# A change to a kernel

A Trainium2 kernel in raw Bass. Each change is traced through the code before it is run; then its result is given, and at the end why.

## The inputs

From the reference program:

~~~python
D_MODEL = 1024
BATCH = 1
SEQ = 1024
DEPTH = 1
N_HEADS_ATTN = 8
N_KV_HEADS = 2
GQA_GROUP = N_HEADS_ATTN // N_KV_HEADS
HEAD_DIM = 64
D_ATTN = N_HEADS_ATTN * HEAD_DIM
D_KV = N_KV_HEADS * HEAD_DIM
N_CONV_GROUPS = 8
D_CONV = D_MODEL - D_ATTN
CONV_WIDTH = 3
CMP_BLOCK = 32
CMP_STRIDE = 16
CMP_HIDDEN = 2 * HEAD_DIM
SEL_BLOCK = 64
SEL_TOPK = 16
WINDOW = 512
Q_CHUNK = 64
D_FF = 2816
FFN_CONV_WIDTH = 3
EPS = 1e-6
NEG = -1e30
BIG = 1e30
PROJ_WIDTHS = [D_ATTN] + [D_KV] * 6 + [3 * N_HEADS_ATTN] + [D_CONV] * 3
W_IN_COLS = sum(PROJ_WIDTHS)
kernel_name = "hymba_nsa_shortconv_convffn"
_drawn_inputs = setup_inputs
def setup_inputs(seed: int = 0) -> dict:
    key = jax.random.key(seed)
    ks = jax.random.split(key, 24)
    nrm = lambda k, shape, s: jax.random.normal(k, shape, jnp.float32) * s
    gain = lambda k, shape: 1.0 + 0.02 * jax.random.normal(k, shape, jnp.float32)
    L = DEPTH
    return {
        "x": nrm(ks[0], (BATCH, SEQ, D_MODEL), 1.0),
        "norm_mix_g": gain(ks[1], (L, D_MODEL)),
        "w_in": nrm(ks[2], (L, D_MODEL, W_IN_COLS), D_MODEL ** -0.5),
        "pos_ck": nrm(ks[3], (L, CMP_BLOCK, HEAD_DIM), 0.1),
        "w_ck1": nrm(ks[4], (L, CMP_BLOCK * HEAD_DIM, CMP_HIDDEN), (CMP_BLOCK * HEAD_DIM) ** -0.5),
        "w_ck2": nrm(ks[5], (L, CMP_HIDDEN, HEAD_DIM), CMP_HIDDEN ** -0.5),
        "pos_cv": nrm(ks[6], (L, CMP_BLOCK, HEAD_DIM), 0.1),
        "w_cv1": nrm(ks[7], (L, CMP_BLOCK * HEAD_DIM, CMP_HIDDEN), (CMP_BLOCK * HEAD_DIM) ** -0.5),
        "w_cv2": nrm(ks[8], (L, CMP_HIDDEN, HEAD_DIM), CMP_HIDDEN ** -0.5),
        "conv_mix_w": nrm(ks[9], (L, CONV_WIDTH, D_CONV), CONV_WIDTH ** -0.5),
        "norm_out_attn_g": gain(ks[10], (L, D_ATTN)),
        "norm_out_conv_g": gain(ks[11], (L, D_CONV)),
        "w_out": nrm(ks[12], (L, D_ATTN + D_CONV, D_MODEL), (D_ATTN + D_CONV) ** -0.5),
        "norm_ffn_g": gain(ks[13], (L, D_MODEL)),
        "w_gate": nrm(ks[14], (L, D_MODEL, D_FF), D_MODEL ** -0.5),
        "w_up": nrm(ks[15], (L, D_MODEL, D_FF), D_MODEL ** -0.5),
        "ffn_conv_w": nrm(ks[16], (L, FFN_CONV_WIDTH, D_FF), FFN_CONV_WIDTH ** -0.5),
        "ffn_conv_b": nrm(ks[17], (L, D_FF), 0.01),
        "w_down": nrm(ks[18], (L, D_FF, D_MODEL), D_FF ** -0.5),
        "norm_final_g": gain(ks[19], (D_MODEL,)),
    }
def setup_inputs(seed=0):
    import zlib
    import numpy as np
    out = dict(_drawn_inputs(seed))
    spreads = {}
    factors = {'pos_ck': 8.0,
     'norm_out_attn_g': 14.555,
     'norm_out_conv_g': 14.884,
     'norm_ffn_g': 4.824,
     'ffn_conv_b': 28.11,
     'norm_final_g': 8.034}
    for name, (base, spread) in spreads.items():
        noise = np.random.default_rng([zlib.crc32(name.encode()), seed]).standard_normal(out[name].shape)
        drawn = base * np.exp(spread * noise) if base else spread * noise
        out[name] = __import__('jax').numpy.asarray(drawn.astype(out[name].dtype))
    for name, factor in factors.items():
        out[name] = (out[name] * factor).astype(out[name].dtype)
    return out
~~~

## The kernel

This version passes the check below. Parts that the changes do not touch are left out, as marked.

~~~python
import numpy as np
import concourse.bass as bass
from concourse import mybir
from contextlib import ExitStack
F32 = mybir.dt.float32
F32R = mybir.dt.float32r
BF16 = mybir.dt.bfloat16
ALU = mybir.AluOpType
ACT = mybir.ActivationFunctionType
AX = mybir.AxisListType
P = 128
D = 1024
T = 1024
KT = D // P
TT = T // P
BANK = 512
HALVES = T // BANK
HEADS, KV, DH = 8, 2, 64
GROUP = HEADS // KV
# ... lines 20 to 22 left out
NCMP = (T - CMP_BLOCK) // CMP_STRIDE + 1
CW = 64
# ... lines 25 to 28 left out
CONV_T = 4
EPS = 1e-6
NEG = -1e30
AR = 10
MR = 6
N_CONV = 3 * CONV_T
N_QKV = HEADS * DH // P + 3 * KV + 1
N_IN = N_CONV + N_QKV
N_OUT = D // P
OUT0 = N_IN
FFN0 = OUT0 + N_OUT
N_UNITS = FFN0 + 3 * FT
RING = 3
P_GMIX, P_GOUT, P_GFFN, P_GFIN = 0, 8, 16, 24
# ... lines 43 to 50 left out
M_ID, M_DIAG, M_EDGE, M_CMP = 0, GROUP * P, (GROUP + 1) * P, (GROUP + 2) * P
NMASK = M_CMP + TT * P
class Steps:
    def __init__(self, eng, sem):
        self.eng, self.sem, self.base, self.local, self.stack = eng, sem, 0, 0, []
    def add(self, ins):
        ins.then_inc(self.sem, 1)
        self.local += 1
    def settle(self):
        self.eng.wait_ge(self.sem, self.base + self.local)
# ... lines 61 to 63 left out
        self.base, self.local = start + per * i, 0
# ... lines 65 to 67 left out
        self.base, self.local = start, per * trips
def key_tiles(i):
    return [(0, j) for j in range(i + 1)] + [(1, j) for j in range(max(0, i - WT), i + 1)] + [(2, 0)]
STEPS = [(i, br, j) for i in range(TT) for br, j in key_tiles(i)]
NS = len(STEPS)
def hybrid_layer(nc, xT, w_units, w_cmp1, w_cmp2, params_d, consts_d, masks_d, alibi_q, alibi_k, outT):
    with ExitStack() as ctx:
        def sb(name, shape, dt=F32):
            return ctx.enter_context(nc.sbuf_tensor(name, shape, dt))
        def sem(name):
            return ctx.enter_context(nc.semaphore(name))
        params = sb("params", [P, NPAR])
        consts = sb("consts", [P, NCON])
        masks = sb("masks", [P, NMASK], BF16)
        w2c = sb("w2c", [P, 2, DH])
        raw = sb("raw", [P, RING, 1024])
        wh = sb("wh", [P, RING, 1024], F32R)
        wl = sb("wl", [P, RING, 1024], F32R)
        F1 = sb("F1", [P, 15, 1024])
# ... lines 87 to 93 stand in the diff
        hidc = sb("hidc", [P, 2, CW])
        posb = sb("posb", [P, 2])
        PS = ctx.enter_context(nc.psum_tensor("PS", [P, 8, BANK], F32))
        def par(c, n=1):
            return params[:, c:c + n] if isinstance(c, int) else params[:, bass.ds(c, n)]
        ident = consts[:, C_ID:C_ID + P]
        ones = consts[:, C_ONE:C_ONE + P]
        def pair(p):
            return PS[:, 2 * p:2 * p + 2, :].rearrange("p a b -> p (a b)")
        Q0, GATE, KV0, Y0, X1 = 0, 4, 5, 11, 5
        U_S, CU_S, CT_S, SQ_S, ACCY = 5, 6, 7, 8, 9
        RF = R1[:, :, :].rearrange("p a b -> p (a b)")
        KCMP, KSEL, KWIN, KEYS = 64, P, P + T, P + 2 * T
# ... lines 107 to 110 left out
        QA = piece(GROUP * T).rearrange("p (i h q) -> p i h q", h=GROUP, q=P)
        QB = piece(GROUP * T).rearrange("p (i h q) -> p i h q", h=GROUP, q=P)
        KA, KB = piece(KEYS), piece(KEYS)
        NV, VW = 2 * TT + 1, DH + 2
        VH = piece(NV * VW).rearrange("p (j d) -> p j d", d=VW)
        VL = piece(NV * VW).rearrange("p (j d) -> p j d", d=VW)
        MH, ML = piece(P), piece(P)
        EB, PTH, PTL = ([buf[:, b // 2, 512 * (b % 2):512 * (b % 2 + 1)] for b in range(4)] for buf in (raw, wh, wl))
        OT = [PBm[:, :, :].rearrange("p a b -> p (a b)")[0:DH + 1, 512 * br:512 * (br + 1)] for br in range(3)]
        RB = PBm[:, :, :].rearrange("p a b -> p (a b)")[:, 0:1024]
# ... lines 121 to 126 stand in the diff
        masks_in = sem("masks_in")
        x_in, aq_in = [sem(f"x_in{k}") for k in range(KT)], sem("aq_in")
        x1_in, out_done = sem("x1_in"), sem("out_done")
        unit_in = [sem(f"unit_in{s}") for s in range(RING)]
        unit_hi, unit_lo, unit_done = sem("unit_hi"), sem("unit_lo"), sem("unit_done")
        dve_step = sem("dve_step")
        sq_ready, acc_ready = sem("sq_ready"), sem("acc_ready")
        ss_ready, ss_read, rt_ready, diag_ready, rb_ready = (sem("ss_ready"), sem("ss_read"), sem("rt_ready"),
                                                             sem("diag_ready"), sem("rb_ready"))
        h_ready, h_hi_ready, h_lo_ready = sem("h_ready"), sem("h_hi_ready"), sem("h_lo_ready")
        v_copied, clear_ready, acc_clear = sem("v_copied"), sem("clear_ready"), sem("acc_clear")
# ... lines 138 to 142 left out
        pos_ready, posb_ready = sem("pos_ready"), sem("posb_ready")
# ... lines 144 to 152 left out
        o_scaled, o_pair, o_ready = sem("o_scaled"), sem("o_pair"), sem("o_ready")
        osq_ready, on_ready, ot_ready, ma_hi, ma_lo = (sem("osq_ready"), sem("on_ready"), sem("ot_ready"),
                                                       sem("ma_hi"), sem("ma_lo"))
# ... lines 156 to 163 left out
        def norm_sums(acc):
            for t in range(TT):
                last = nc.tensor.matmul(PS[:, 6, t:t + 1], acc[:, t * P:(t + 1) * P], ones[:, 0:1],
                                        start=True, stop=True)
            last.then_inc(ss_ready, 1)
        def norm_spread(pe, m):
            pe.wait_ge(diag_ready, m + 1)
            for h in range(HALVES):
                last = nc.tensor.matmul(PS[:, 6 + h, :], ones, RB[:, h * BANK:(h + 1) * BANK],
                                        start=True, stop=True)
            last.then_inc(rb_ready, 1)
        def norm_act(act, m):
            act.wait_ge(ss_read, m + 1 + (m > 1))
            nc.scalar.activation(small[:, 8:16], small[:, 0:8], ACT.Sqrt).then_inc(rt_ready, 1)
        def norm_dve(dve, steps, m, width):
            dve.wait_ge(ss_ready, m + 1)
# ... lines 180 to 183 left out
            nc.vector.tensor_tensor(RB.rearrange("p (t q) -> p t q", t=TT),
                                    ident.rearrange("p (o q) -> p o q", o=1).broadcast_to([P, TT, P]),
                                    small[:, 24:32].rearrange("p (t o) -> p t o", o=1).broadcast_to([P, TT, P]),
                                    ALU.mult).then_inc(diag_ready, 1)
# ... lines 188 to 196 left out
        def load(sp, base, coef, i, k):
            slot, held, n = at(base, coef, i, k)
            sp.wait_ge(unit_lo, n - RING + 1)
            src = w_units[n] if isinstance(n, int) else w_units[bass.ds(n, 1), :, :].rearrange("o p n -> (o p) n")
            sp.dma_start(raw[:, slot, :], src).then_inc(unit_in[slot], 16)
        def split_hi(act, base, coef, i, k, free=False):
            slot, held, n = at(base, coef, i, k)
            act.wait_ge(unit_in[slot], 16 * held)
            if not free and (not isinstance(n, int) or n >= RING):
                act.wait_ge(unit_done, n - RING + 1)
            nc.scalar.activation(wh[:, slot, :], raw[:, slot, :], ACT.Copy).then_inc(unit_hi, 1)
        def split_lo(dve, base, coef, i, k, free=False):
            slot, held, n = at(base, coef, i, k)
            dve.wait_ge(unit_hi, n + 1)
            if not free and (not isinstance(n, int) or n >= RING):
# ... lines 212 to 236 stand in the diff
        CMP_IN_B = [BANK + (P if i >= WT else 0) for i in range(TT)]
        ENDS = [s + 1 for s in range(NS) if s + 1 == NS or STEPS[s + 1][:2] != STEPS[s][:2]]
        STEP_OF_TURN = [ENDS[3 * i + 2] + 2 for i in range(TT)]
        def act_at(par, e, part):
            return R2[:, 4 * par + 2 * e + part, :]
        T1 = [F1[:, 0, :], F1[:, 1, :]]
        SA = [F1[:, 2, :], F1[:, 3, :]]
# ... lines 244 to 248 left out
        def _(sp):
# ... lines 250 to 263 left out
            sp.wait_ge(mc_lo, CONV_T)
# ... lines 265 to 272 left out
            sp.wait_ge(k_hi, 2 * KV)
            sp.wait_ge(k_lo, 4 * KV)
            sp.wait_ge(v_copied, KV)
            sp.wait_ge(ck_ready, 4 * KV)
            sp.wait_ge(hid_ready, 2 * KV)
            for k in range(KT):
                sp.dma_start(F1[:, X1 + k, :], xT[k]).then_inc(x1_in, 16)
            sp.wait_ge(pt_lo, KV * NS)
# ... lines 281 to 283 left out
            with sp.Fori(0, (N_UNITS - 28) // 3) as i:
                for k in range(3):
                    load(sp, 27, 3, i, k)
            load(sp, N_UNITS - 1, 0, 0, 0)
            for k in range(KT):
                sp.wait_ge(out_ready, k + 1)
                sp.dma_start(outT[k], F1[:, X1 + k, :]).then_inc(out_done, 16)
            sp.wait_ge(out_done, 16 * KT)
# ... lines 292 to 302 stand in the diff
            pool.wait_ge(clear_ready, 4)
            nc.gpsimd.memset(f32(VH[:, :, DH:DH + 1]), 1.0).then_inc(clear_ready, 1)
            pool.dma_start(KB[DH:DH + AR + MR, :], alibi_k).then_inc(ak_in, 16)
            with pool.Fori(0, KV) as g:
                pool.dma_start(QB[DH:DH + AR, :, :, :].rearrange("r i h q -> r (i h q)"),
                               alibi_q[bass.ds(g, 1)].rearrange("o r n -> (o r) n")).then_inc(aq_in, 16)
                w = GROUP * DH
                for i in range(TT):
                    pool.wait_ge(o_scaled, TT * g + i + 1)
                    nc.gpsimd.tensor_tensor(OSUM[:, 0:w], OSUM[:, 0:w], OSUM[:, w:2 * w], ALU.add).then_inc(o_pair, 1)
                    pool.wait_ge(o_pair, TT * g + i + 1)
                    nc.gpsimd.tensor_tensor(F1[:, bass.ds(Q0 + 2 * g, 2), i * P:(i + 1) * P],
# ... lines 315 to 321 stand in the diff
                nc.gpsimd.tensor_tensor(h_lo(k), F1[:, k % 2, :], f32(h_hi(k)), ALU.subtract).then_inc(h_lo_ready, 1)
            nc.gpsimd.memset(ACC, 0.0).then_inc(acc_clear, 1)
        @block.scalar
        def _(act):
            for k in range(KT):
                act.wait_ge(x_in[k], 16)
                if k > 2:
                    act.wait_ge(acc_ready, k - 2)
                dst = F1[:, 10, :] if k == 0 else F1[:, 8 + k % 2, :]
# ... lines 331 to 341 stand in the diff
                nc.scalar.activation(F1[:, U_S, :], pair(0), ACT.Copy).then_inc(u_ready, 1)
                split_hi(act, 3, 3, i, 0)
                act.wait_ge(cu_ready, i + 1)
                nc.scalar.activation(F1[:, CT_S, :], F1[:, CU_S, :], ACT.Copy, scale=par(P_CONV + 3 * i + 2))\
                    .then_inc(tap_ready, 1)
                split_hi(act, 4, 3, i, 0)
                act.wait_ge(y_ready, i + 1)
                nc.scalar.activation(F1[:, SQ_S, :], F1[:, bass.ds(Y0 + i, 1), :].rearrange("p o t -> p (o t)"),
                                     ACT.Square).then_inc(ysq_ready, 1)
            def evac(base, coef, i, k, slot):
                _, _, n = at(base, coef, i, k)
                act.wait_ge(unit_done, n + 1)
                nc.scalar.activation(slot, pair(n_pair(base + k)), ACT.Copy).then_inc(qkv_ready, 1)
# ... lines 355 to 358 left out
            split_hi(act, 15, 0, 0, 0)
            evac(13, 0, 0, 0, F1[:, 1, :])
            for k in range(CONV_T):
                act.wait_ge(yn_ready, k + 1)
                nc.scalar.activation(R2[:, k, :], F1[:, Y0 + k, :], ACT.Copy).then_inc(mc_hi, 1)
            with act.Fori(0, 2) as i:
                for k in range(3):
                    split_hi(act, 16, 3, i, k)
                    evac(14, 3, i, k, F1[:, bass.ds(3 * i + k + 2, 1), :].rearrange("p o t -> p (o t)"))
            for n in range(20, 23):
                if n + 2 < 24:
                    split_hi(act, n + 2, 0, 0, 0)
                evac(n, 0, 0, 0, F1[:, n - 12, :])
# ... lines 372 to 381 stand in the diff
                    return F1[half * DH:(half + 1) * DH, bass.ds(KV0 + 3 * g + what, 1), :].rearrange("p o t -> p (o t)")
                def to_compress(dst, half):
                    nc.scalar.activation(dst[0:DH, :], kv_rows(2, half), ACT.Copy).then_inc(ck_ready, 1)
# ... lines 385 to 390 stand in the diff
                    rows = slice((h % 2) * DH, (h % 2 + 1) * DH)
                    src = F1[rows, bass.ds(Q0 + 2 * g + h // 2, 1), :].rearrange("p o (i q) -> p (o i) q", q=P)
                    for dst in (QA[rows, :, h, :], QB[0:DH, :, h, :]):
                        nc.scalar.activation(dst, src, ACT.Copy, scale=DH ** -0.5).then_inc(q_hi, 1)
                to_compress(CK, 0)
                for half in range(2):
                    nc.scalar.activation(KA[half * DH:(half + 1) * DH, KSEL + half * T:KSEL + (half + 1) * T], kv_rows(0, half),
                                         ACT.Copy).then_inc(k_hi, 1)
# ... lines 399 to 401 left out
                for rows in (slice(0, DH), slice(DH, P)):
                    nc.scalar.activation(KA[rows, KCMP:KCMP + NCMP], PS[0:DH, 6, P:P + NCMP], ACT.Copy)\
                        .then_inc(kc_hi, 1)
                for h in range(1, GROUP):
                    queries(h)
                nc.scalar.activation(RB, F1[:, bass.ds(KV0 + 3 * g + 1, 1), :].rearrange("p o t -> p (o t)"), ACT.Copy)\
                    .then_inc(v_copied, 1)
                to_compress(CV, 1)
                act.wait_ge(mt_ready, g + 1)
                nc.scalar.activation(MH[0:96, :], PS[0:96, 0, 0:P], ACT.Copy).then_inc(mt_hi, 1)
                act.wait_ge(vt_ready, g + 1)
                nc.scalar.activation(VH[:, 0:2 * TT, 0:DH].rearrange("p (b j) d -> p b j d", b=2),
                                     pair(2).rearrange("p (j b d) -> p b j d", b=2, d=DH), ACT.Copy).then_inc(v_hi, 1)
# ... lines 415 to 421 stand in the diff
                            act.wait_ge(pv_done, NS * g + s - 3)
                        nc.scalar.activation(PTH[s % 4], PS[:, s % 4, :], ACT.Exp).then_inc(pt_hi, 1)
                        nc.scalar.activation(EB[s % 4], PS[:, s % 4, :], ACT.Exp).then_inc(e_ready, 1)
                    if s - 2 in ENDS and ENDS.index(s - 2) % 3 == 1:
                        n = ENDS.index(s - 2)
                        act.wait_ge(pv_done, NS * g + s - 2)
# ... lines 428 to 443 stand in the diff
                d = n - OUT0
                act.wait_ge(x1_ready, d + 1)
                if not isinstance(d, int) or d:
# ... lines 447 to 453 stand in the diff
                for k in range(3):
                    residual_square(OUT0 + 2, 3, i, k)
            norm_act(act, 2)
            for k in range(KT):
                act.wait_ge(h_ready, KT + k + 1)
                nc.scalar.activation(h_hi(k), F1[:, k % 2, :], ACT.Copy).then_inc(h_hi_ready, 1)
            def gated(base, coef, i, k, e, f, par_pair, down):
                _, _, n = at(base, coef, i, k)
                split_hi(act, base + 2, coef, i, k)
                act.wait_ge(unit_done, n + 1)
                nc.scalar.activation(T1[e], pair(2 * e), ACT.Identity, scale=par(P_FCW + 3 * f + 2), bias=par(P_FCB + f))\
                    .then_inc(g_tap, 1)
                split_hi(act, base + 2, coef, i, k + 1)
# ... lines 467 to 471 left out
                if down is not None:
                    act.wait_ge(unit_done, down)
                nc.scalar.activation(act_at(par_pair, e, 0), SA[e], ACT.Copy).then_inc(a_hi, 1)
# ... lines 475 to 483 left out
            for k in range(KT):
                act.wait_ge(down_added, 10 * KT + k + 1)
                if k > 1:
                    act.wait_ge(acc2_ready, k - 1)
                nc.scalar.activation(SQ[k % 2], F1[:, X1 + k, :], ACT.Square).then_inc(x2sq_ready, 1)
            norm_act(act, 3)
        @block.vector
        def _(dve):
            steps = Steps(dve, dve_step)
            for k in range(1, KT):
                dve.wait_ge(sq_ready, k + 1)
                if k > 1:
                    dve.wait_ge(acc_ready, k - 1)
                nc.vector.tensor_tensor(F1[:, 10, :], F1[:, 10, :], F1[:, 8 + k % 2, :], ALU.add).then_inc(acc_ready, 1)
# ... lines 498 to 508 stand in the diff
                y = F1[:, bass.ds(Y0 + i, 1), :].rearrange("p o t -> p (o t)")
                cu, tap = F1[:, CU_S, :], F1[:, CT_S, :]
                split_lo(dve, 2, 3, i, 0, free=True)
                dve.wait_ge(u_ready, i + 1)
                dve.wait_ge(unit_done, 3 * i + 2)
                nc.vector.tensor_tensor(cu, pair(1), F1[:, U_S, :], ALU.mult).then_inc(cu_ready, 1)
                split_lo(dve, 3, 3, i, 0)
                dve.wait_ge(tap_ready, i + 1)
                dve.wait_ge(cu_ready, i + 1)
                for lag in (1, 2):
                    steps.add(nc.vector.scalar_tensor_tensor(tap[:, lag:], cu[:, 0:T - lag], par(P_CONV + 3 * i + 2 - lag),
                                                             tap[:, lag:], ALU.mult, ALU.add))
                    steps.settle()
                split_lo(dve, 4, 3, i, 0)
                dve.wait_ge(unit_done, 3 * i + 3)
                nc.vector.tensor_tensor(y, pair(2), tap, ALU.mult).then_inc(y_ready, 1)
                dve.wait_ge(ysq_ready, i + 1)
                nc.vector.tensor_tensor(F1[:, ACCY, :], F1[:, ACCY, :], F1[:, SQ_S, :], ALU.add).then_inc(accy_ready, 1)
# ... lines 527 to 531 left out
            for k in range(CONV_T):
                nc.vector.scalar_tensor_tensor(F1[:, Y0 + k, :], F1[:, Y0 + k, :], par(P_GOUT + 4 + k), pair(3),
                                               ALU.mult, ALU.mult).then_inc(yn_ready, 1)
# ... lines 535 to 538 left out
            with dve.Fori(0, 2) as i:
                for k in range(3):
                    split_lo(dve, 16, 3, i, k)
            for n in range(22, 24):
                split_lo(dve, n, 0, 0, 0)
            dve.wait_ge(gexp_ready, 1)
            steps.add(nc.vector.tensor_scalar_add(gates[:, :, :], gates[:, :, :], 1.0))
            steps.settle()
            steps.add(nc.vector.reciprocal(gates[:, :, :], gates[:, :, :]))
            steps.settle()
            for g in range(KV):
                g3 = gates[:, :, (3 * g + 2) * GROUP:(3 * g + 3) * GROUP]
                steps.add(nc.vector.tensor_tensor(g3, g3, consts[:, C_VALID:C_VALID + TT]
# ... lines 552 to 557 stand in the diff
                    rows, other = slice(half * DH, (half + 1) * DH), slice((1 - half) * DH, (2 - half) * DH)
                    cols = slice(KSEL + half * T, KSEL + (half + 1) * T)
                    dve.wait_ge(k_hi, 2 * g + half + 1)
                    nc.vector.tensor_copy(KA[other, cols], f32(KA[rows, cols])).then_inc(k_lo, 1)
                    nc.vector.tensor_tensor(KB[0:DH, cols],
                                            F1[rows, bass.ds(KV0 + 3 * g, 1), :].rearrange("p o t -> p (o t)"),
                                            f32(KA[rows, cols]), ALU.subtract).then_inc(k_lo, 1)
                def queries(h, tiles):
                    e = h % 2
                    rows, other = slice(e * DH, (e + 1) * DH), slice((1 - e) * DH, (2 - e) * DH)
                    dve.wait_ge(q_hi, 2 * GROUP * g + 2 * h + 1)
                    nc.vector.scalar_tensor_tensor(QA[other, tiles, h, :],
                                                   F1[rows, bass.ds(Q0 + 2 * g + h // 2, 1), :]
# ... lines 571 to 577 left out
                nc.vector.tensor_tensor(KB[0:DH, KCMP:KCMP + NCMP], PS[0:DH, 6, P:P + NCMP],
                                        f32(KA[0:DH, KCMP:KCMP + NCMP]), ALU.subtract).then_inc(kc_lo, 1)
# ... lines 580 to 597 left out
                nc.vector.tensor_tensor(ML[0:96, :], PS[0:96, 0, 0:P], f32(MH[0:96, :]), ALU.subtract).then_inc(mt_lo, 1)
                dve.wait_ge(v_hi, g + 1)
                nc.vector.tensor_tensor(VL[:, 0:2 * TT, 0:DH].rearrange("p (b j) d -> p b j d", b=2),
                                        pair(2).rearrange("p (j b d) -> p b j d", b=2, d=DH),
                                        f32(VH[:, 0:2 * TT, 0:DH]).rearrange("p (b j) d -> p b j d", b=2),
                                        ALU.subtract).then_inc(v_lo, 1)
                dve.wait_ge(kc_hi, 3 * g + 3)
                nc.vector.tensor_tensor(VL[KCMP:KCMP + NCMP, 2 * TT, 0:DH], PS[0:NCMP, 7, P:P + DH],
                                        f32(VH[KCMP:KCMP + NCMP, 2 * TT, 0:DH]), ALU.subtract).then_inc(kc_lo, 1)
# ... lines 607 to 615 left out
                def scale(i):
                    steps.settle()
                    if i:
                        dve.wait_ge(o_ready, TT * g + i)
                    nc.vector.tensor_tensor(
                        OSUM.rearrange("p (a n d) -> p a n d", a=2, d=DH), turned[:, :, :, 0:DH],
                        factor.rearrange("p (a n o) -> p a n o", a=2, o=1).broadcast_to([P, 2, 6, DH]), ALU.mult)\
                        .then_inc(o_scaled, 1)
                for s in range(NS + 6):
                    if s < NS:
                        dve.wait_ge(e_ready, NS * g + s + 1)
                        nc.vector.tensor_tensor(PTL[s % 4], EB[s % 4], f32(PTH[s % 4]), ALU.subtract).then_inc(pt_lo, 1)
                    if s - 1 in ENDS and ENDS.index(s - 1) % 3 != 1:
                        n = ENDS.index(s - 1)
                        dve.wait_ge(pv_done, NS * g + s - 1)
                        if n and n % 3 == 0:
                            dve.wait_ge(ot_turned, TT * g + n // 3)
                        nc.vector.tensor_copy(OT[n % 3], PS[0:DH + 1, 4 + n % 2, :]).then_inc(ot_copied, 1)
                    for later, part in ((1, invert), (2, weigh), (3, scale)):
# ... lines 635 to 643 stand in the diff
                o = F1[:, 0:4, t * P:(t + 1) * P]
# ... lines 645 to 651 stand in the diff
            def residual(base, coef, i, k):
                split_lo(dve, base + 2, coef, i, k)
                _, _, n = at(base, coef, i, k)
                d = n - OUT0
                dve.wait_ge(unit_done, n + 1)
                x1 = F1[:, bass.ds(X1 + d, 1), :].rearrange("p o t -> p (o t)")
                nc.vector.tensor_tensor(x1, pair((base + k) % 3), x1, ALU.add).then_inc(x1_ready, 1)
                dve.wait_ge(x1sq_ready, d + 1)
# ... lines 660 to 666 stand in the diff
                for k in range(3):
                    residual(OUT0 + 2, 3, i, k)
            norm_dve(dve, steps, 2, D)
            dve.wait_ge(rb_ready, 3)
            for k in range(KT):
                if k > 1:
                    dve.wait_ge(h_lo_ready, KT + k - 1)
                nc.vector.scalar_tensor_tensor(F1[:, k % 2, :], F1[:, X1 + k, :], par(P_GFFN + k), pair(3),
                                               ALU.mult, ALU.mult).then_inc(h_ready, 1)
            def gated(base, coef, i, k, e, f, par_pair):
                _, _, n = at(base, coef, i, k)
                split_lo(dve, base + 2, coef, i, k)
# ... lines 679 to 683 left out
                nc.vector.scalar_tensor_tensor(T1[e][:, 2:], gate[:, 0:T - 2], par(P_FCW + 3 * f), T1[e][:, 2:],
                                               ALU.mult, ALU.add).then_inc(taps_ready, 1)
                split_lo(dve, base + 2, coef, i, k + 1)
                dve.wait_ge(unit_done, n + 2)
                dve.wait_ge(silu_ready, f + 1)
                nc.vector.tensor_tensor(SA[e], SA[e], pair(2 * e + 1), ALU.mult).then_inc(a_ready, 1)
# ... lines 690 to 692 left out
            def add_down(d, counted, n):
                if d < KT - 1:
                    dve.wait_ge(down_done, counted + d + 1)
                else:
                    dve.wait_ge(unit_done, n)
                x1 = F1[:, X1 + d, :]
                nc.vector.tensor_tensor(x1, pair(DOWN_PAIRS[d]), x1, ALU.add).then_inc(down_added, 1)
# ... lines 700 to 712 left out
            dve.wait_ge(acc_clear, 3)
            for d in range(KT + 1):
                if d < KT:
                    add_down(d, (KT - 1) * 10, N_UNITS)
                if d:
# ... lines 718 to 720 left out
                    nc.vector.tensor_tensor(ACC, ACC, SQ[(d - 1) % 2], ALU.add).then_inc(acc2_ready, 1)
            norm_dve(dve, steps, 3, D)
            dve.wait_ge(rb_ready, 4)
            for k in range(KT):
                nc.vector.scalar_tensor_tensor(F1[:, X1 + k, :], F1[:, X1 + k, :], par(P_GFIN + k), pair(3),
                                               ALU.mult, ALU.mult).then_inc(out_ready, 1)
        @block.tensor
        def _(pe):
            pe.wait_ge(consts_in, 32)
# ... lines 730 to 738 stand in the diff
            unit_matmuls(pe, 12, 0, 0, 0, 0, h_hi, h_lo)
            pe.wait_ge(accy_ready, CONV_T)
            norm_sums(F1[:, ACCY, :])
            pe.wait_ge(cu_ready, CONV_T)
            unit_matmuls(pe, 13, 0, 0, 0, 1, h_hi, h_lo)
            norm_spread(pe, 1)
            pe.wait_ge(y_ready, CONV_T)
            with pe.Fori(0, 3) as i:
                for k in range(3):
                    unit_matmuls(pe, 14, 3, i, k, (14 + k) % 3, h_hi, h_lo)
            pe.wait_ge(qkv_ready, N_QKV)
            for t in range(TT):
                last = nc.tensor.transpose(PS[:, 4 + t // 4, (t % 4) * P:(t % 4 + 1) * P], F1[:, GATE, t * P:(t + 1) * P],
                                           ident)
            last.then_inc(gt_ready, 1)
# ... lines 754 to 756 left out
            pe.wait_ge(mc_lo, CONV_T)
            for kv in range(2):
                for l in range(CMP_BLOCK // 2):
                    c = (P_POSK, P_POSV)[kv] + l
                    last = nc.tensor.matmul(PS[:, 6, kv:kv + 1], W1C[:, kv, l, :], params[:, c:c + 1], start=l == 0,
                                            stop=l == CMP_BLOCK // 2 - 1)
            last.then_inc(pos_ready, 1)
            pe.wait_ge(gexp_ready, 1)
            pe.wait_ge(posb_ready, 1)
            pe.wait_ge(ak_in, 16)
            pe.wait_ge(clear_ready, 5)
            with pe.Fori(0, KV) as g:
                def compressed_hidden(kv, src):
                    pe.wait_ge(ck_ready, 4 * g + 2 * kv + 2)
                    for l in range(CMP_BLOCK // 2):
                        last = nc.tensor.matmul(PS[:, 6 + kv, 0:NCMP], W1C[:, kv, l, :],
                                                src[:, 2 * l:2 * l + CMP_STRIDE * (NCMP - 1) + 1:CMP_STRIDE],
                                                start=l == 0, stop=l == CMP_BLOCK // 2 - 1)
                    last.then_inc(hid_ready, 1)
# ... lines 776 to 793 left out
                for b in range(NR):
# ... lines 795 to 797 left out
                    if i == 0:
                        pe.wait_ge(q_hi, 2 * GROUP * g + 2 * h + 2)
                        pe.wait_ge(q_lo, 2 * GROUP * g + 2 * h + 2)
# ... lines 801 to 817 left out
                    last = mask(bank + 2, b_diag, M_DIAG, P)
                    if not lead:
                        scores(bank + 3, CMP_IN_B[i] - BANK, h, i, KCMP, CW, True)
                        last = mask(bank + 2, CMP_IN_B[i], cmp_mask, CW)
                    last.then_inc(sb_ready, 1)
# ... lines 823 to 827 left out
                for t in range(TT):
                    last = nc.tensor.transpose(PS[:, 4 + t // 4, (t % 4) * P:(t % 4 + 1) * P], RB[:, t * P:(t + 1) * P],
                                               ident)
                last.then_inc(vt_ready, 1)
# ... lines 832 to 836 left out
                def key_scores(s):
                    i, br, j = STEPS[s]
                    if s > 3:
                        pe.wait_ge(e_ready, NS * g + s - 3)
                    out, key = PS[:, s % 4, :], (KSEL, KWIN, 0)[br] + j * P
                    cols = slice(key, key + P)
# ... lines 843 to 847 left out
                    last = nc.tensor.matmul(out, KB[0:DH + AR + MR, cols], flat(QB[0:DH + AR + MR, i, :, :]),
                                            start=False, stop=mask is None)
                    if mask is not None:
                        last = nc.tensor.matmul(out, masks[:, mask:mask + P], masks[:, M_ID:M_ID + GROUP * P],
                                                start=False, stop=True)
                    last.then_inc(st_ready, 1)
                def values(s):
                    i, br, j = STEPS[s]
                    pe.wait_ge(pt_lo, NS * g + s + 1)
                    first, end = s == 0 or STEPS[s - 1][:2] != (i, br), s + 1 in ENDS
# ... lines 858 to 866 left out
                    nc.tensor.matmul(out, VH[:, n, 0:DH + 1], PTL[s % 4], start=False, stop=end).then_inc(pv_done, 1)
                def turn(i):
                    pe.wait_ge(ot_copied, 2 * (TT * g + i + 1))
                    pe.wait_ge(win_copied, TT * g + i + 1)
                    if i:
                        pe.wait_ge(o_scaled, TT * g + i)
                    for n in range(3 * GROUP):
                        last = nc.tensor.transpose(PS[:, 6 + n // 6, (n % 6) * VW:(n % 6) * VW + DH + 1],
                                                   OT[n // GROUP][:, (n % GROUP) * P:(n % GROUP + 1) * P],
                                                   ident[0:DH + 1, 0:DH + 1])
                    last.then_inc(ot_turned, 1)
                key_scores(0)
                key_scores(1)
                key_scores(2)
                pe.wait_ge(v_lo, g + 1)
                pe.wait_ge(kc_lo, 2 * g + 2)
                for s in range(NS + 3):
                    if s + 3 < NS:
                        key_scores(s + 3)
                    if s < NS:
# ... lines 887 to 913 stand in the diff
                for d in range(KT):
                    p = DOWN_PAIRS[d]
                    if d in (0, 4):
                        pe.wait_ge(a_ready, pairs_read[d // 4])
                    if d in (2, 3, 6, 7):
                        pe.wait_ge(down_added, before + d - 1)
                    for a in range(2):
                        w_h, w_l = (w[:, units[a][0], d * P:(d + 1) * P] for w in (wh, wl))
                        for h in range(HALVES):
                            out, cols = PS[:, 2 * p + h, :], slice(h * BANK, (h + 1) * BANK)
                            nc.tensor.matmul(out, w_h, act_at(par_pair, a, 0)[:, cols], start=a == 0, stop=False)
                            nc.tensor.matmul(out, w_h, act_at(par_pair, a, 1)[:, cols], start=False, stop=False)
                        for h in range(HALVES):
                            out, cols = PS[:, 2 * p + h, :], slice(h * BANK, (h + 1) * BANK)
                            last = nc.tensor.matmul(out, w_l, act_at(par_pair, a, 0)[:, cols], start=False, stop=a == 1)
                        if d == KT - 1:
                            last.then_inc(unit_done, 1)
                    if d < KT - 1:
                        last.then_inc(down_done, 1)
# ... lines 933 to 944 left out
            pe.wait_ge(acc2_ready, KT)
# ... lines 946 to 963 left out
def _shape_constants():
# ... lines 965 to 971 left out
    m[:, M_ID:M_ID + GROUP * P] = np.tile(np.eye(P), (1, GROUP))
# ... lines 973 to 994 left out
    for br, cols in enumerate((slice(P, P + T), slice(P + T, P + 2 * T), slice(0, P))):
        ak[[AR + br, AR + 3 + br], cols] = 1.0
    return consts, m, aq, ak
def kernel(x, norm_mix_g, w_in, pos_ck, w_ck1, w_ck2, pos_cv, w_cv1, w_cv2, conv_mix_w, norm_out_attn_g,
# ... lines 999 to 1012 left out
    cols = lambda a, n: np.asarray(a).reshape(n, P).T
# ... lines 1014 to 1017 left out
    first = lambda a: np.asarray(a)[0].reshape(16, P, P).transpose(1, 0, 2).reshape(P, 2, 1024)
# ... lines 1019 to 1032 left out
~~~

## The check

Each version is built for the chip and then run in the instruction-level simulator with its race detector on. The run must end, and the outputs must be finite and agree with the reference within bounds. A version can fail by a data race, a semaphore race, a deadlock, NaN or inf, wrong values, a read of memory that it has not written, or a refusal by the build. The simulator fills memory that was never written with NaN and refuses most reads of bytes that still belong to an earlier tile.

## Change 1, to the kernel above

~~~diff
--- before.py
+++ after.py
@@ -87,7 +87,8 @@
         R1 = sb("R1", [P, 16, 1024], F32R)
         R2 = sb("R2", [P, 8, 1024], F32R)
         PBm = sb("PBm", [P, 2, 768])
-        small = sb("small", [P, 64])
+        small = sb("small", [P, 56])
+        head_ss = sb("head_ss", [P, KV * TT])
         gates = sb("gates", [P, TT, 3 * HEADS])
         nmax = sb("nmax", [P, 3, TT, GROUP])
         coef = sb("coef", [P, 2, 3 * GROUP])
@@ -121,6 +122,7 @@
         CK, CV = raw[:, 1, :], raw[:, 2, :]
         W1C = F1[:, Y0:Y0 + 4, :].rearrange("p a b -> p (a b)").rearrange("p (k l h) -> p k l h", k=2, l=16)
         OSUM = F1[:, GATE, 0:3 * GROUP * DH]
+        SQ_HEADS = F1[:, GATE, 3 * GROUP * DH:].rearrange("p (a b) -> p a b", a=2)
         def f32(ap):
             return ap.bitcast(F32)
         consts_in, late_in, w1_in, ak_in = sem("consts_in"), sem("late_in"), sem("w1_in"), sem("ak_in")
@@ -212,25 +214,35 @@
                 dve.wait_ge(unit_done, n - RING + 1)
             nc.vector.tensor_tensor(wl[:, slot, :], raw[:, slot, :], f32(wh[:, slot, :]), ALU.subtract)\
                 .then_inc(unit_lo, 1)
-        def unit_matmuls(pe, base, coef, i, k, p, hi, lo, order=range(KT), arrives=None):
+        def unit_tile(slot, p, hi, lo, kt, first, end):
+            w_h, w_l = wh[:, slot, kt * P:(kt + 1) * P], wl[:, slot, kt * P:(kt + 1) * P]
+            for h in range(HALVES):
+                out, cols = PS[:, 2 * p + h, :], slice(h * BANK, (h + 1) * BANK)
+                nc.tensor.matmul(out, w_h, hi(kt)[:, cols], start=first, stop=False)
+                nc.tensor.matmul(out, w_h, lo(kt)[:, cols], start=False, stop=False)
+            for h in range(HALVES):
+                out, cols = PS[:, 2 * p + h, :], slice(h * BANK, (h + 1) * BANK)
+                last = nc.tensor.matmul(out, w_l, hi(kt)[:, cols], start=False, stop=end)
+            return last
+        def unit_matmuls(pe, base, coef, i, k, p, hi, lo, order=range(KT), part=None):
             slot, held, n = at(base, coef, i, k)
             pe.wait_ge(unit_lo, n + 1)
-            for kt in order:
-                if arrives:
-                    arrives(kt)
-                w_h, w_l = wh[:, slot, kt * P:(kt + 1) * P], wl[:, slot, kt * P:(kt + 1) * P]
-                first, end = kt == order[0], kt == order[-1]
-                for h in range(HALVES):
-                    out, cols = PS[:, 2 * p + h, :], slice(h * BANK, (h + 1) * BANK)
-                    nc.tensor.matmul(out, w_h, hi(kt)[:, cols], start=first, stop=False)
-                    nc.tensor.matmul(out, w_h, lo(kt)[:, cols], start=False, stop=False)
-                for h in range(HALVES):
-                    out, cols = PS[:, 2 * p + h, :], slice(h * BANK, (h + 1) * BANK)
-                    last = nc.tensor.matmul(out, w_l, hi(kt)[:, cols], start=False, stop=end)
-            last.then_inc(unit_done, 1)
+            for kt in part or order:
+                last = unit_tile(slot, p, hi, lo, kt, kt == order[0], kt == order[-1])
+            if kt == order[-1]:
+                last.then_inc(unit_done, 1)
+        def two_units(pe, n, h_count):
+            pe.wait_ge(unit_lo, n + 2)
+            for kt in range(KT):
+                pe.wait_ge(h_lo_ready, h_count + kt + 1)
+                for a in range(2):
+                    last = unit_tile((n + a) % RING, a, h_hi, h_lo, kt, kt == 0, kt == KT - 1)
+                    if kt == KT - 1:
+                        last.then_inc(unit_done, 1)
         h_hi, h_lo = (lambda k: R1[:, k, :]), (lambda k: R1[:, 8 + k, :])
         m_hi = lambda k: R1[:, k, :] if k < 4 else R2[:, k - 4, :]
         m_lo = lambda k: R1[:, 4 + k, :] if k < 4 else R2[:, k, :]
+        OT_PAIRS = [(OUT0 + 2) % 3, 3] * 2
         ROWS = [(h, i) for h in range(GROUP) for i in range(TT)]
         NR = len(ROWS)
         CMP_FIRST = [(i + 1) % 4 != 0 for i in range(TT)]
@@ -292,11 +304,11 @@
         @block.gpsimd
         def _(pool):
             pool.dma_start(masks[:, :], masks_d).then_inc(masks_in, 16)
+            pool.wait_ge(ss_ready, 1)
+            nc.gpsimd.memset(F1[:, ACCY, :], 0.0).then_inc(acc_clear, 1)
             for k in range(KT):
                 pool.wait_ge(h_hi_ready, k + 1)
                 nc.gpsimd.tensor_tensor(h_lo(k), F1[:, k, :], f32(h_hi(k)), ALU.subtract).then_inc(h_lo_ready, 1)
-            pool.wait_ge(ss_ready, 1)
-            nc.gpsimd.memset(F1[:, ACCY, :], 0.0).then_inc(acc_clear, 1)
             pool.wait_ge(unit_done, N_IN)
             for pad, value in ((KA[:, 0:P], 0.0), (KB[0:DH, 0:P], 0.0), (VH, 0.0), (VL, 0.0)):
                 nc.gpsimd.memset(f32(pad), value).then_inc(clear_ready, 1)
@@ -315,7 +327,7 @@
                                             OSUM[:, 0:w].rearrange("p (a b) -> p a b", a=2),
                                             OSUM[:, 2 * w:3 * w].rearrange("p (a b) -> p a b", a=2), ALU.add)\
                         .then_inc(o_ready, 1)
-            pool.wait_ge(o_ready, KV * TT)
+            pool.wait_ge(osq_ready, KV * TT)
             nc.gpsimd.memset(ACC, 0.0).then_inc(acc_clear, 1)
             for k in range(KT):
                 pool.wait_ge(h_hi_ready, KT + k + 1)
@@ -331,11 +343,10 @@
                 nc.scalar.activation(dst, F1[:, k, :], ACT.Square).then_inc(sq_ready, 1)
             norm_act(act, 0)
             split_hi(act, 0, 0, 0, 0)
+            split_hi(act, 1, 0, 0, 0)
             for k in range(KT):
                 act.wait_ge(h_ready, k + 1)
                 nc.scalar.activation(h_hi(k), F1[:, k, :], ACT.Copy).then_inc(h_hi_ready, 1)
-            split_hi(act, 1, 0, 0, 0)
-            act.wait_ge(h_lo_ready, KT)
             with act.Fori(0, CONV_T) as i:
                 split_hi(act, 2, 3, i, 0, free=True)
                 act.wait_ge(unit_done, 3 * i + 1)
@@ -372,10 +383,7 @@
             act.wait_ge(gt_ready, 1)
             nc.scalar.activation(gates[:, :, :], PS[:, 4:6, :].rearrange("p a (b c) -> p (a b) c", c=P)[:, :, 0:3 * HEADS],
                                  ACT.Exp, scale=-1.0).then_inc(gexp_ready, 1)
-            act.wait_ge(pos_ready, 1)
-            nc.scalar.activation(posb[:, :], PS[:, 6, 0:2], ACT.Copy).then_inc(posb_ready, 1)
             act.wait_ge(clear_ready, 5)
-            act.wait_ge(posb_ready, 1)
             act.wait_ge(unit_lo, N_IN + 1)
             with act.Fori(0, KV) as g:
                 def kv_rows(what, half):
@@ -385,6 +393,7 @@
                     nc.scalar.activation(dst[DH:P, 0:T - 1], kv_rows(2, half)[:, 1:T], ACT.Copy).then_inc(ck_ready, 1)
                 def hidden(kv):
                     act.wait_ge(hid_ready, 2 * g + kv + 1)
+                    act.wait_ge(posb_ready, 1)
                     nc.scalar.activation(hidc[:, kv, 0:NCMP], PS[:, 6 + kv, 0:NCMP], ACT.Gelu_apprx_tanh,
                                          bias=posb[:, kv:kv + 1]).then_inc(gelu_ready, 1)
                 def queries(h):
@@ -415,7 +424,7 @@
                 hidden(1)
                 act.wait_ge(kvc_ready, 2 * g + 2)
                 nc.scalar.activation(VH[KCMP:KCMP + NCMP, 2 * TT, 0:DH], PS[0:NCMP, 7, P:P + DH], ACT.Copy).then_inc(kc_hi, 1)
-                for s in range(NS + 3):
+                for s in range(NS + 7):
                     if s < NS:
                         act.wait_ge(st_ready, NS * g + s + 1)
                         if s > 3:
@@ -428,16 +437,18 @@
                         if n > 1:
                             act.wait_ge(ot_turned, TT * g + n // 3)
                         nc.scalar.activation(OT[1], PS[0:DH + 1, 4 + n % 2, :], ACT.Copy).then_inc(win_copied, 1)
+                    if s - 5 in STEP_OF_TURN:
+                        i = STEP_OF_TURN.index(s - 5)
+                        act.wait_ge(o_ready, TT * g + i + 1)
+                        nc.scalar.activation(SQ_HEADS, F1[:, bass.ds(Q0 + 2 * g, 2), i * P:(i + 1) * P], ACT.Square,
+                                             accum_out=head_ss[:, bass.ds(TT * g + i, 1)]).then_inc(osq_ready, 1)
                 act.wait_ge(pv_done, NS * g + NS)
-            act.wait_ge(o_ready, KV * TT)
-            for t in range(TT):
-                nc.scalar.activation(PS[:, t, :].rearrange("p (a b) -> p a b", a=4), F1[:, 0:4, t * P:(t + 1) * P],
-                                     ACT.Square, accum_out=small[:, 56 + t:57 + t]).then_inc(osq_ready, 1)
+            split_hi(act, 24, 0, 0, 0, free=True)
             act.wait_ge(ss_read, 3)
             nc.scalar.activation(small[:, 8:16], small[:, 0:8], ACT.Sqrt).then_inc(rt_ready, 1)
             for k in range(4):
                 act.wait_ge(ot_ready, k + 1)
-                nc.scalar.activation(m_hi(k), pair(k), ACT.Copy, scale=par(P_GOUT + k)).then_inc(ma_hi, 1)
+                nc.scalar.activation(m_hi(k), pair(OT_PAIRS[k]), ACT.Copy, scale=par(P_GOUT + k)).then_inc(ma_hi, 1)
             def residual_square(base, coef, i, k):
                 split_hi(act, base + 2, coef, i, k)
                 _, _, n = at(base, coef, i, k)
@@ -447,7 +458,6 @@
                     act.wait_ge(acc1_ready, d)
                 nc.scalar.activation(SQ[0], F1[:, bass.ds(X1 + d, 1), :].rearrange("p o t -> p (o t)"), ACT.Square)\
                     .then_inc(x1sq_ready, 1)
-            split_hi(act, 24, 0, 0, 0)
             residual_square(OUT0, 0, 0, 0)
             residual_square(OUT0 + 1, 0, 0, 0)
             with act.Fori(0, 2) as i:
@@ -498,11 +508,11 @@
             dve.wait_ge(consts_in, 32)
             norm_dve(dve, steps, 0, D)
             split_lo(dve, 0, 0, 0, 0)
+            split_lo(dve, 1, 0, 0, 0)
             dve.wait_ge(rb_ready, 1)
             for k in range(KT):
                 nc.vector.scalar_tensor_tensor(F1[:, k, :], F1[:, k, :], par(P_GMIX + k), pair(3), ALU.mult, ALU.mult)\
                     .then_inc(h_ready, 1)
-            split_lo(dve, 1, 0, 0, 0)
             dve.wait_ge(acc_clear, 1)
             with dve.Fori(0, CONV_T) as i:
                 steps.enter(i, CONV_T, 2)
@@ -552,6 +562,8 @@
                                                   .rearrange("p (t o) -> p t o", o=1).broadcast_to([P, TT, GROUP]),
                                                   ALU.mult))
             steps.settle()
+            dve.wait_ge(pos_ready, 1)
+            nc.vector.tensor_copy(posb[:, :], PS[:, 6, 0:2]).then_inc(posb_ready, 1)
             with dve.Fori(0, KV) as g:
                 steps.enter(g, KV, 2 * TT)
                 for half in range(2):
@@ -635,9 +647,12 @@
                         if s - later in STEP_OF_TURN:
                             part(STEP_OF_TURN.index(s - later))
                 steps.leave()
-            dve.wait_ge(osq_ready, TT)
-            nc.vector.tensor_scalar(small[:, 0:8], small[:, 56:64], 1.0 / (HEADS * DH), EPS, ALU.mult, ALU.add)\
+            dve.wait_ge(osq_ready, KV * TT)
+            steps.add(nc.vector.tensor_tensor(small[:, 0:8], head_ss[:, 0:TT], head_ss[:, TT:2 * TT], ALU.add))
+            steps.settle()
+            nc.vector.tensor_scalar(small[:, 0:8], small[:, 0:8], 1.0 / (HEADS * DH), EPS, ALU.mult, ALU.add)\
                 .then_inc(ss_read, 1)
+            split_lo(dve, 24, 0, 0, 0, free=True)
             dve.wait_ge(rt_ready, 3)
             newton(steps)
             for t in range(TT):
@@ -645,7 +660,7 @@
                 nc.vector.tensor_scalar(o, o, small[:, 24 + t:25 + t], None, ALU.mult).then_inc(on_ready, 1)
             for k in range(4):
                 dve.wait_ge(ma_hi, k + 1)
-                nc.vector.scalar_tensor_tensor(m_lo(k), pair(k), par(P_GOUT + k), f32(m_hi(k)), ALU.mult, ALU.subtract)\
+                nc.vector.scalar_tensor_tensor(m_lo(k), pair(OT_PAIRS[k]), par(P_GOUT + k), f32(m_hi(k)), ALU.mult, ALU.subtract)\
                     .then_inc(ma_lo, 1)
             dve.wait_ge(x1_in, 16 * KT)
             dve.wait_ge(acc_clear, 2)
@@ -660,7 +675,6 @@
                 if not isinstance(d, int) or d:
                     dve.wait_ge(acc1_ready, d)
                 nc.vector.tensor_tensor(ACC, ACC, SQ[0], ALU.add).then_inc(acc1_ready, 1)
-            split_lo(dve, 24, 0, 0, 0)
             residual(OUT0, 0, 0, 0)
             residual(OUT0 + 1, 0, 0, 0)
             with dve.Fori(0, 2) as i:
@@ -730,9 +744,10 @@
             pe.wait_ge(acc_ready, KT - 1)
             norm_sums(F1[:, 10, :])
             norm_spread(pe, 0)
-            arrives = lambda kt: pe.wait_ge(h_lo_ready, kt + 1)
-            with pe.Fori(0, CONV_T) as i:
-                unit_matmuls(pe, 0, 3, i, 0, 0, h_hi, h_lo, arrives=arrives)
+            two_units(pe, 0, 0)
+            unit_matmuls(pe, 2, 0, 0, 0, 2, h_hi, h_lo)
+            with pe.Fori(1, CONV_T) as i:
+                unit_matmuls(pe, 0, 3, i, 0, 0, h_hi, h_lo)
                 unit_matmuls(pe, 1, 3, i, 0, 1, h_hi, h_lo)
                 unit_matmuls(pe, 2, 3, i, 0, 2, h_hi, h_lo)
             pe.wait_ge(u_ready, CONV_T)
@@ -887,27 +902,32 @@
                         values(s)
                     if s in STEP_OF_TURN:
                         turn(STEP_OF_TURN.index(s))
-                pe.wait_ge(o_ready, TT * g + TT)
+                pe.wait_ge(o_scaled, TT * g + TT)
+            order = [4, 5, 6, 7, 0, 1, 2, 3]
+            for n in (OUT0, OUT0 + 1):
+                unit_matmuls(pe, n, 0, 0, 0, n % 3, m_hi, m_lo, order, order[:4])
+            pe.wait_ge(on_ready, TT)
             for k in range(4):
-                pe.wait_ge(on_ready, TT)
+                if k > 1:
+                    pe.wait_ge(ma_lo, k - 1)
                 for t in range(TT):
-                    last = nc.tensor.transpose(PS[:, 2 * k + t // 4, (t % 4) * P:(t % 4 + 1) * P],
+                    last = nc.tensor.transpose(PS[:, 2 * OT_PAIRS[k] + t // 4, (t % 4) * P:(t % 4 + 1) * P],
                                                F1[:, k, t * P:(t + 1) * P], ident)
                 last.then_inc(ot_ready, 1)
-            order = [4, 5, 6, 7, 0, 1, 2, 3]
-            pe.wait_ge(ma_lo, 4)
-            unit_matmuls(pe, OUT0, 0, 0, 0, OUT0 % 3, m_hi, m_lo, order)
-            unit_matmuls(pe, OUT0 + 1, 0, 0, 0, (OUT0 + 1) % 3, m_hi, m_lo, order)
+            for kt in order[4:]:
+                pe.wait_ge(ma_lo, kt + 1)
+                for n in (OUT0, OUT0 + 1):
+                    unit_matmuls(pe, n, 0, 0, 0, n % 3, m_hi, m_lo, order, [kt])
             with pe.Fori(0, 2) as i:
                 for k in range(3):
                     unit_matmuls(pe, OUT0 + 2, 3, i, k, (OUT0 + 2 + k) % 3, m_hi, m_lo, order)
             pe.wait_ge(acc1_ready, N_OUT)
             norm_sums(ACC)
             norm_spread(pe, 2)
-            arrives = lambda kt: pe.wait_ge(h_lo_ready, KT + kt + 1)
             pe.wait_ge(x1_ready, N_OUT)
-            for k in range(4):
-                unit_matmuls(pe, FFN0, 0, 0, k, k, h_hi, h_lo, arrives=arrives if k == 0 else None)
+            two_units(pe, FFN0, KT)
+            for k in (2, 3):
+                unit_matmuls(pe, FFN0, 0, 0, k, k, h_hi, h_lo)
             def down(base, coef, i, k, par_pair, pairs_read, counted, before):
                 units = [at(base, coef, i, k + a) for a in range(2)]
                 pe.wait_ge(unit_lo, units[1][2] + 1)
~~~

### Trace

**Step 1. The hunks.**
1. `small` shrinks from 64 to 56 columns; new `head_ss` [P, 16].
2. New view `SQ_HEADS`, columns 768 to 1023 of F1 slot 4.
3. `unit_matmuls` is split into `unit_tile` plus an optional `part`; new `two_units`; new `OT_PAIRS`.
4. Pool: the ACCY memset moves ahead of the `h_lo` loop.
5. Pool: the ACC memset waits on `osq_ready` 16 instead of `o_ready` 16.
6. ACT: the split of unit 1 comes earlier, and the `h_lo_ready` wait goes.
7. ACT: the `posb` copy goes; `hidden` waits `posb_ready`.
8. ACT: the attention loop becomes `range(NS + 7)` with a Square per turn into `SQ_HEADS`/`head_ss`, incrementing `osq_ready`; the eight-Square block goes. The split of unit 24 moves up with `free=True`, and pairs come from `OT_PAIRS`.
9. DVE: the split of unit 1 moves up; `posb` is copied here; `osq_ready` is awaited at 16, followed by an add of two halves; the split of unit 24 moves up.
10. PE: `two_units` at both starts, the conv loop from 1, out units 23 and 24 in parts, transposes into pairs 1 and 3.

**Step 2. Constants.** P = 128, TT = KT = 8, N_IN = 12 + 11 = 23, OUT0 = 23, FFN0 = 31. The line for WT is left out; WINDOW = 512 suggests 4, but the argument in step 6 does not need its value.

**Step 3. Start of the kernel.** `two_units(pe, 0, 0)` waits `unit_lo` 2, then `h_lo_ready` 1 to 8, and writes pairs 0 and 1 (banks 0 to 3), while `norm_spread` holds banks 6 and 7. At kt = 7 units 0 and 1 each increment `unit_done`, in order, so it stands at 2. Unit 2 makes it 3, and the loop from i = 1 continues with units 3, 4 and 5. Does the removed ACT wait on `h_lo_ready` expose F1 slot 5, which Pool still reads as h? ACT writes U_S only after `unit_done` 3i + 1, which follows PE's wait for `h_lo_ready` 8. Closed by `pe.wait_ge(h_lo_ready, h_count + kt + 1)`.

The early memset of F1 slot 9 follows `ss_ready` 1, which PE posts after `acc_ready` 7, so DVE has read every square that stood there. Closed.

**Step 4. `posb`.** Does DVE read bank 6 while PE writes it? DVE waits `pos_ready` 1; PE goes on to `compressed_hidden` only after `posb_ready` 1. DVE may read PSUM. ACT's bias read waits `posb_ready`. No gap here.

**Step 5. The Square itself.** Source F1[:, ds(Q0 + 2g, 2), 128 columns] and output `SQ_HEADS` are both [P, 2, 128]. OSUM covers columns 0 to 767 of the slot, so the two are disjoint. The read follows `act.wait_ge(o_ready, TT * g + i + 1)`, Pool's increment for that tile. `head_ss` has no visible initial write, so its 16 columns come only from these 16 accumulator outputs: column 8g + i.

**Step 6. Does every turn reach its Square?** `ENDS` holds s + 1 at each change of (i, branch), plus s + 1 == NS at the end. Each i has three branches, so there are 24 entries, and the last, ENDS[23], equals NS. `STEP_OF_TURN[i] = ENDS[3 * i + 2] + 2`, so STEP_OF_TURN[7] = NS + 2.

The first turn: with i = 0 the branches have 1, 1 and 1 tiles, ENDS[2] = 3, STEP_OF_TURN[0] = 5, and the Square falls at s = 10. A middle turn falls at ENDS[3i + 2] + 7, inside the range as well.

The last turn: `if s - 5 in STEP_OF_TURN` needs s = NS + 2 + 5 = NS + 7. The loop is `for s in range(NS + 7)`, whose last s is NS + 6. With WT = 4, NS is 36 + 30 + 8 = 74: the Square needs s = 81 and the loop stops at 80.

The other engines serve as a comparison. PE's turn falls at s = NS + 2 in `range(NS + 3)`, which reaches it. DVE's `scale` has later = 3, so s = NS + 5 in `range(NS + 6)`, which reaches it. Only ACT's range is one short. For both values of g the Square for i = 7 is never emitted.

**Step 7. What the missing Square does.** The removed block was the other incrementer of `osq_ready`; the printed code now increments it only in this loop. Count: 7 per g, 14 in all. DVE then runs `dve.wait_ge(osq_ready, KV * TT)`, that is 16. It never passes. Pool's `pool.wait_ge(osq_ready, KV * TT)` is stuck in the same way.

The rest follow. ACT issues the split of unit 24, then waits `ss_read` 3, which DVE would post after its own wait. PE does the first half of unit 23, then `unit_matmuls` for unit 24 waits `unit_lo` 25, which DVE's `split_lo` of 24 would post after the same wait. SP waits for later `unit_lo` counts or `out_ready`. All five stand still. The unwritten `head_ss` columns 7 and 15 are never read, because the add lies behind the same wait.

**Step 8. Could a fault be met earlier?** Does ACT's new wait on `o_ready` inside the loop block itself? The Square for i = 0 is at s = 10. DVE's `scale` for it runs at s = 8, after `e_ready` for step 8, which ACT has already posted. Pool then adds and posts `o_ready`. No cycle there.

Successive Squares write `SQ_HEADS` on one engine. The PSUM page of the Trainium skill calls the ScalarE queue strict FIFO, and later waits of ACT on `st_ready`, which PE posts after newer `e_ready` counts, lie between two Squares. No race shows here.

**Step 9. Remaining places.** The `free=True` split of unit 24 writes wh slot 0, which holds PTH[0] and PTH[1]. It follows `act.wait_ge(pv_done, NS * g + NS)`, so PE has read them; DVE's wl write follows `unit_hi` 25 and thus the same wait. Units 23 and 24 use pairs 2 and 0, `OT_PAIRS` gives 1 and 3, so the open groups share no bank with the transposes. Reuse of pairs 1 and 3 for k = 2 and 3 waits `ma_lo` 1 and 2. `two_units(pe, FFN0, KT)` uses slots 1 and 2 and waits `unit_lo` 33. Growth in SBUF is 8 fp32 columns, 32 bytes per partition.

**Step 10. Weighing.** The one certain fault is the loop bound: `osq_ready` ends at 14 against waits for 16 on DVE and Pool, on every schedule. Nothing printed before that point shows a race or a bad read. The forecast is that the run stops after attention with engines waiting for ever.

Verdict before the run: it deadlocks (chance of passing: 3 in 100).

### Result

The version failed with a data race.

~~~text
RaceCondition: Single-core race (core 0)
WRITE(F1) without proper synchronization with prior op READ(F1) which is Pool instruction #38, but this WRITE is only synchronized with Pool instructions through #37.
Prior Instruction I-367 :  PL TensorTensor out=[dt.float32@F1_set:R[Pool_tmp_372][[15360, 128], [1024, 2], [1, 128]]] in=[dt.float32@F1_set+4096:[[15360, 128], [1, 256]], dt.float32@F1_set+4608:[[15360, 128], [1, 256]]] op=AluOpType.add  update:S[o_ready]++1
Current Instruction I-2224 : DVE TensorTensor wait:S[dve_step]>=R[DVE_tmp_2221] out=[dt.float32@F1_set+4096:[[15360, 128], [1, 768]]] in=[dt.float32@PS_set+3072:[[4096, 128], [512, 2], [66, 6], [1, 64]], dt.float32@coef_set+12:[[24, 128], [1, 12], [0, 64]]] op=AluOpType.mult  update:S[o_scaled]++1
~~~

## Trying a fix

Step 6 found the short loop, but the run fails before step 7's deadlock. DVE I-2224 is `scale`, writing the 768 columns of `OSUM`. Pool I-367, its #38, is the second add, which reads them. `scale(i)` waits on `o_ready` only `if i:`, so for g = 1, i = 0 nothing direct orders it after Pool's last add of g = 0. Formerly PE's end-of-group wait on `o_ready` did so; the change turned it into `o_scaled`, which precedes that add. ACT's Square for i = 7 would wait `o_ready` 8, before any `e_ready` of g = 1 that DVE awaits, but it needs s = NS + 7 and `range(NS + 7)` ends at NS + 6. A repair must emit that Square. One more trip restores both the ordering and `osq_ready` 16; a wait in `scale` alone would leave the deadlock.

~~~diff
--- before.py
+++ after.py
@@ -425,5 +425,5 @@
                 act.wait_ge(kvc_ready, 2 * g + 2)
                 nc.scalar.activation(VH[KCMP:KCMP + NCMP, 2 * TT, 0:DH], PS[0:NCMP, 7, P:P + DH], ACT.Copy).then_inc(kc_hi, 1)
-                for s in range(NS + 7):
+                for s in range(NS + 8):
                     if s < NS:
                         act.wait_ge(st_ready, NS * g + s + 1)
~~~

ACT now waits `o_ready` 8 before it enters g = 1, and DVE's first `scale` there follows an `e_ready` posted later, so the read of `OSUM` is complete. `osq_ready` reaches 8 per group, 16 in all, and all of `head_ss` is written. The added trip creates no cycle: DVE scales at NS + 5 without needing ACT beyond it. The remaining risk is the code after attention, which no run has reached, with its split accumulation groups and left-out lines. Chance of passing: 86 in 100.

The patched version passed the check.

The run confirms that this one-line patch ends the race and that the kernel completes with correct results in the simulator; it was not run on a chip. It cures the fault, since the missing Square brings both its wait and its increment, and it gives up no part of the change. The deadlock predicted for the unpatched count of 14 was never reached in a run. The guard `if i:` in `scale` still leaves i = 0 to ACT's wait.

## Why change 1 failed

The rule: before an engine overwrites a buffer that another engine reads, the completion of that engine's last read must be awaited, directly or through a chain of waits. Before the change PE's `pe.wait_ge(o_ready, TT * g + TT)` gave that chain for the next group.

The architecture overview of the Trainium skill says that engines synchronize only through semaphores. Whether the write would overtake the read on a chip was not tried.

The trace in hindsight. Step 6 found the faulty line, and step 7's count of 14 stands. Step 8 went wrong: asking whether a fault could come earlier, it examined a cycle on ACT and races between Squares only. Step 1 passed over `pe.wait_ge(o_scaled, TT * g + TT)`, and no later step visited it. The missing Square was treated as a lost increment, never as a lost wait.

The attention loop of g = 1 runs before DVE reaches its wait for `osq_ready` 16, so the race is met before the hang. Step 10's claim that nothing printed earlier shows a race is therefore false. The forecast of a stop after attention was wrong for the same reason.

To carry over. When a loop bound drops the last pass of a block, list the waits lost with it as well as the increments, and check whether a wait removed elsewhere in the same change relied on that block to keep a reused buffer ordered into the next outer trip.
